# A change to a kernel

A Trainium2 kernel in Tile for eight cores. Each change is traced through the code before it is run; then its result is given, and at the end why.

## The inputs

From the reference program:

~~~python
D_MODEL = 2048
BATCH = 1
SEQ = 256
DEPTH = 1
N_MIXERS = 2
EPS = 1e-6
ML_HEADS = 8
ML_DQK = 128
ML_DV = 256
ML_CHUNK = 64
GATE_CAP = 15.0
SW_HEADS = 32
SW_KV_HEADS = 4
SW_HEAD_DIM = 64
SW_WINDOW = 128
SW_BLOCK = 128
D_FF = 5632
CONV_WIDTH = 3
kernel_name = "hybrid_mlstm_swa_convffn_adaln"
_drawn_inputs = setup_float32
def setup_float32(seed: int = 0) -> dict:
    key = jax.random.key(0)
    ks = jax.random.split(key, 24)
    D, F = D_MODEL, D_FF
    H = ML_HEADS
    ml_in = 2 * H * ML_DQK + 2 * H * ML_DV + 2 * H
    sw_in = (SW_HEADS + 2 * SW_KV_HEADS) * SW_HEAD_DIM
    def nrm(k, shape, scale):
        return jax.random.normal(k, shape, jnp.float32) * scale
    f_bias = jnp.linspace(3.0, 6.0, H, dtype=jnp.float32)
    gate_bias = jnp.concatenate([nrm(ks[4], (H,), 0.1), f_bias + nrm(ks[5], (H,), 0.1)])
    return {
        "x": nrm(ks[0], (BATCH, SEQ, D), 1.0),
        "c": nrm(ks[1], (BATCH, D), 1.0),
        "l0_w_mod": nrm(ks[2], (D, 6 * D), 0.5 * D ** -0.5),
        "l0_b_mod": nrm(ks[3], (6 * D,), 0.01),
        "l0_w_in": nrm(ks[6], (D, ml_in), D ** -0.5),
        "l0_gate_bias": gate_bias,
        "l0_h_norm": 1.0 + nrm(ks[7], (H * ML_DV,), 0.02),
        "l0_w_out": nrm(ks[8], (H * ML_DV, D), (H * ML_DV) ** -0.5),
        "l0_w_up": nrm(ks[9], (D, 2 * F), D ** -0.5),
        "l0_conv_w": nrm(ks[10], (CONV_WIDTH, 2 * F), CONV_WIDTH ** -0.5),
        "l0_conv_b": nrm(ks[11], (2 * F,), 0.01),
        "l0_w_down": nrm(ks[12], (F, D), F ** -0.5),
        "l1_w_mod": nrm(ks[13], (D, 6 * D), 0.5 * D ** -0.5),
        "l1_b_mod": nrm(ks[14], (6 * D,), 0.01),
        "l1_w_qkv": nrm(ks[15], (D, sw_in), D ** -0.5),
        "l1_q_norm": 1.0 + nrm(ks[16], (SW_HEAD_DIM,), 0.02),
        "l1_k_norm": 1.0 + nrm(ks[17], (SW_HEAD_DIM,), 0.02),
        "l1_sinks": nrm(ks[18], (SW_HEADS,), 1.0),
        "l1_w_out": nrm(ks[19], (SW_HEADS * SW_HEAD_DIM, D), (SW_HEADS * SW_HEAD_DIM) ** -0.5),
        "l1_w_up": nrm(ks[20], (D, 2 * F), D ** -0.5),
        "l1_conv_w": nrm(ks[21], (CONV_WIDTH, 2 * F), CONV_WIDTH ** -0.5),
        "l1_conv_b": nrm(ks[22], (2 * F,), 0.01),
        "l1_w_down": nrm(ks[23], (F, D), F ** -0.5),
    }
def setup_float32(seed=0):
    import zlib
    import numpy as np
    out = dict(_drawn_inputs(seed))
    spreads = {}
    factors = {'l0_b_mod': 4.938, 'l0_h_norm': 78.974, 'l0_conv_b': 87.613}
    for name, (base, spread) in spreads.items():
        noise = np.random.default_rng([zlib.crc32(name.encode()), seed]).standard_normal(out[name].shape)
        drawn = base * np.exp(spread * noise) if base else spread * noise
        out[name] = __import__('jax').numpy.asarray(drawn.astype(out[name].dtype))
    for name, factor in factors.items():
        out[name] = (out[name] * factor).astype(out[name].dtype)
    return out
def setup_inputs():
    return {k: jnp.asarray(v).astype(jnp.bfloat16) for k, v in setup_float32(0).items()}
~~~

## The kernel

This version passes the check below.

~~~python
import concourse.bass as bass
import concourse.tile as tile
from concourse import mybir
from concourse.libnrt import PhysicalAddress, get_dma_mask_from_physical, logical_to_physical_core_id
from concourse.masks import make_identity
BF = mybir.dt.bfloat16
F32 = mybir.dt.float32
ACT = mybir.ActivationFunctionType
ALU = mybir.AluOpType
D = 2048
S = 256
NH = 8
DK = 128
DV = 256
FF = 5632
FC = FF // 8
KT = D // 128
EPS = 1e-6
CAP = 15.0
GROUPS = [list(range(8))]
def input_shard_spec():
    return {}
def kernel(tc, ins, outs):
    nc = tc.nc
    with nc.allow_non_contiguous_dma(reason="per-core column slices"), nc.allow_low_precision(
        reason="bf16 operands"
    ):
        _body(tc, nc, ins, outs[0])
def _body(tc, nc, ins, out):
    x_d = ins["x"]
    w_mod = ins["l0_w_mod"]
    w_in = ins["l0_w_in"]
    w_out = ins["l0_w_out"]
    w_up = ins["l0_w_up"]
    w_down = ins["l0_w_down"]
    pe, act, dve, pool, sp = nc.tensor, nc.scalar, nc.vector, nc.gpsimd, nc.sync
    ET = mybir.EngineType
    with (
        tc.sbuf_pool(name="per", bufs=1) as per,
        tc.sbuf_pool(name="wk", bufs=2) as wk,
        tc.sbuf_pool(name="wmp", bufs=3) as wmp,
        tc.psum_pool(name="pm", bufs=5) as pm,
        tc.psum_pool(name="pt", bufs=3) as pt,
        tc.manual_schedule(engines={ET.PE, ET.Activation, ET.DVE, ET.Pool, ET.SP}),
    ):
        def P(shape, dt, name):
            return per.tile(shape, dt, name=name)
        ev0 = P([128, 8, 20], F32, "ev0")
        ev1 = [P([128, 8, 2, 128], BF, f"ev1_{h}") for h in range(2)]
        U = 129
        NU = 2 * U + 2
        ev2 = P([128, 2, 8, NU], BF, "ev2")
        PIECES = [(0, 0, 256), (1, 0, 128), (1, 128, 128)]
        ev3 = [P([128, 8, n], BF, f"ev3_{i}") for i, (_, _, n) in enumerate(PIECES)]
        ev4 = [P([128, 8, 256], BF, f"ev4_{t}") for t in range(2)]
        qkx = P([128, 3, S], BF, "qkx")
        shared = [ev0, qkx, *ev1, ev2, *ev3, *ev4]
        history = []
        last = [4]
        held = []
        def load(dst, src, depth=4):
            depth = last[0] = max(depth, last[0] - 1)
            i = sp.dma_start(out=dst, in_=src)
            while held:
                tc.add_manual_dep(i.ins, held.pop(), mybir.DependencyInfo(
                    mybir.DependencyClass.Sync, mybir.DependencyReason.DATA), reason="let an exchange go first")
            if len(history) >= depth:
                tc.add_manual_dep(i.ins, history[-depth], mybir.DependencyInfo(
                    mybir.DependencyClass.Sync, mybir.DependencyReason.DATA), reason="bounded load queue")
            history.append(i.ins.name)
        c16 = P([16, 128], BF, "c16")
        act.dma_start(out=c16[:], in_=ins["c"][0, :].rearrange("(k p) -> k p", p=128))
        xr = per.tile([128, 2, D], BF, name="xr", tag="big8")
        def load_x(t):
            for h in range(2):
                load(xr[:, t, h * 1024:(h + 1) * 1024], x_d[0, t * 128:(t + 1) * 128, h * 1024:(h + 1) * 1024])
        load_x(0)
        load_x(1)
        pid = nc.partition_id(engines=[ET.SP, ET.Pool, ET.DVE])
        act.preload_act_table_set("natural_log_exp_and_others")
        wmod_v = w_mod.rearrange("(k p) (s n) -> p k s n", p=128, s=6)
        def load_mod_part(w, seg, k, end, step):
            while k < end:
                n = KT - k if KT - k == 4 else step
                load(w[:, k:k + n, :], wmod_v[:, k:k + n, seg, bass.ds(pid * 256, 256)])
                k += n
        def load_mod(seg, step=4, end=KT):
            w = wmp.tile([128, KT, 256], BF, name=f"wm{seg}", tag="wm")
            load_mod_part(w, seg, 0, end, step)
            return w
        wsc1 = load_mod(1)
        wsh1 = load_mod(0)
        idb = P([128, 128], BF, "idb")
        make_identity(nc, idb[:])
        st = P([14, 128], BF, "st")
        pool.dma_start(out=st[0:12, :], in_=ins["l0_b_mod"].rearrange("(s n) -> s n", s=6)[:, bass.ds(pid * 256, 256)]
                       .rearrange("s (j p) -> s j p", p=128))
        pool.dma_start(out=st[12:14, :], in_=ins["l0_h_norm"][bass.ds(pid * 256, 256)].rearrange("(j p) -> j p", p=128))
        gb = P([128, 2], BF, "gb")
        pool.dma_start(out=gb[:], in_=ins["l0_gate_bias"].rearrange("(a h) -> a h", h=8)[:, bass.ds(pid, 1)]
                       .rearrange("a h -> (a h)").partition_broadcast(128))
        win_v = w_in.rearrange("(k p) n -> p k n", p=128)
        mine0 = P([128, 20], F32, "mine0")
        pool.dma_start(out=mine0[:, 4:20].bitcast(BF).rearrange("p (k n) -> p k n", k=2),
                       in_=win_v[:, bass.ds(pid * 2, 2), 6144:6160])
        xs = P([128, 2, 256], BF, "xs")
        for t in range(2):
            pool.tensor_copy(xs[:, t, :], xr[:, t, bass.ds(pid * 256, 256)])
        epst = P([128, 1], F32, "epst")
        dve.memset(epst[:], EPS)
        idf = P([128, 128], F32, "idf")
        make_identity(nc, idf[:])
        maskT = P([128, 128], BF, "maskT")
        dve.memset(maskT[:], 0.0)
        pool.affine_select(out=maskT[:], in_=maskT[:], compare_op=ALU.is_ge, fill=-30000.0,
                           base=0, pattern=[[1, 128]], channel_multiplier=-1)
        tri = P([128, 128], BF, "tri")
        dve.memset(tri[:], 1.0)
        pool.affine_select(out=tri[:], in_=tri[:], compare_op=ALU.is_ge, fill=0.0,
                           base=0, pattern=[[1, 128]], channel_multiplier=-1)
        zer = P([128, 512], BF, "zer")
        dve.memset(zer[:], 0.0)
        win = per.tile([128, KT * 784], BF, name="win", tag="win")
        wqk = win[:, KT * 16:KT * 272].rearrange("p (k n) -> p k n", k=KT)
        wv = win[:, KT * 272:KT * 528].rearrange("p (k n) -> p k n", k=KT)
        wo = win[:, KT * 528:KT * 784].rearrange("p (k n) -> p k n", k=KT)
        qk0 = (pid // 2) * 256 + (pid % 2) * 1024
        def load_qk(k0, k1):
            for k in range(k0, k1, 2):
                load(wqk[:, k:k + 2, :], win_v[:, k:k + 2, bass.ds(qk0, 256)], 7)
        load_qk(0, 10)
        wout = P([128, KT, 256], BF, "wout")
        wu = P([128, 2, KT, 512], BF, "wu")
        wuc = P([128, 2, KT, 256], BF, "wuc")
        wup_v = w_up.rearrange("(k p) (a n) -> p k a n", p=128, a=2)
        def load_up(c, a, chunks):
            for k, n in chunks:
                dst = wu[:, a, k:k + n, c * 256:(c + 1) * 256] if c < 2 else wuc[:, a, k:k + n, :]
                load(dst, wup_v[:, k:k + n, a, bass.ds(pid * FC + min(c * 256, FC - 256), 256)])
        wd = per.tile([128, 6, D], BF, name="wd", tag="win")
        def load_rest():
            for c in range(3):
                for a in range(2):
                    if c or a:
                        load_up(c, a, [(k, 4) for k in range(0, KT, 4)])
            for k in range(6):
                lo = 64 if k == 5 else 0
                for h in range(1 if lo else 2):
                    w = D if lo else D // 2
                    load(wd[lo:128, k, h * w:(h + 1) * w],
                         w_down[bass.ds(pid * FC + k * 128, 128 - lo), h * w:(h + 1) * w])
            return load_mod(5)
        v1 = P([128, 2, 256], BF, "v1")
        aT = P([128, 6, S], BF, "aT")
        onesb = P([128, 1], BF, "onesb")
        onesbb = P([128, 128], BF, "onesbb")
        negf = P([1, 128], BF, "negf")
        with tc.collective(replica_groups=GROUPS, shared_outs=[b[:] for b in shared], sems=14) as cc:
            sems = list(cc.sems)
            def exchange(dst, src, pattern, rearrange=False):
                sem = sems.pop(0)
                kw = dict(rearrange=pattern) if rearrange else dict(repeat=pattern)
                cc.remote_dma_broadcast_einops(dst, src, remote_sem=sem, **kw)
                cc.wait_inc(sem, 16, acquire=[dst])
            def point_to_point(target, dst, src, engines):
                sem = sems.pop(0)
                for arm in tc.SwitchCoreId([ET.Pool], n=512):
                    rank = arm.logical % 8
                    to = logical_to_physical_core_id(arm.logical - rank + target(rank), arm.node_id_4, trn_type="TRN2")
                    mask, n = 0, 0
                    for e in range(16):
                        if n < engines and get_dma_mask_from_physical(arm.pa.phys, to) >> e & 1:
                            mask, n = mask | 1 << e, n + 1
                    assert n == engines
                    pa = PhysicalAddress.from_phys(to, node_id=arm.node_id_4)
                    cc.remote_dma(dst(rank), src(rank), remote_sem=sem, pid=pa.pnc, routing_id=pa.rid, dma_engine_mask=mask)
                return sem
            pc = pt.tile([128, 16], BF, name="pc", tag="t")
            pe.transpose(pc[:], c16[:], idb[0:16, 0:16])
            ce = wk.tile([128, 16], F32, name="ce")
            act.activation(ce[:], pc[:], ACT.Exp, scale=-1.0)
            dve.tensor_scalar(ce[:], ce[:], 1.0, None, ALU.add)
            dve.reciprocal(ce[:], ce[:])
            sc = P([128, 16], BF, "sc")
            scf = P([128, 16], F32, "scf")
            dve.tensor_tensor(scf[:], ce[:], pc[:], ALU.mult)
            dve.tensor_copy(sc[:], scf[:])
            dve.memset(onesb[:], 1.0)
            dve.memset(onesbb[:], 1.0)
            dve.memset(negf[:], -1.0)
            dve.memset(aT[0:64, 5, :], 0.0)
            xnT = P([128, KT, S], BF, "xnT")
            def warm(n):
                pw = pt.tile([128, 512], F32, name="pw", tag="t")
                for _ in range(n):
                    pe.matmul(pw[:], idb[:], zer[:], start=True, stop=True)
            def gemv_start(w):
                ps = [pt.tile([128, 1], F32, name="pg", tag="t") for _ in range(2)]
                for g in range(4):
                    gemv_part(ps, w, g)
                return ps
            def gemv_part(ps, w, g):
                for j in range(2):
                    for k in range(4 * g, 4 * g + 4):
                        pe.matmul(ps[j][:], w[:, k, j * 128:(j + 1) * 128], sc[:, k:k + 1], start=k == 0, stop=k == KT - 1)
            def gemv_end(ps, dst, seg):
                for j in range(2):
                    b = cols[:, seg * 2 + j:seg * 2 + j + 1]
                    if j:
                        act.activation(dst[:, j:j + 1], ps[j][:], ACT.Identity, bias=b)
                    else:
                        i = dve.tensor_scalar(dst[:, j:j + 1], ps[j][:], b, None, ALU.add)
                return i.ins.name
            def gemv(w, dst, seg):
                ps = pt.tile([128, 2], F32, name="pg", tag="t")
                for j in range(2):
                    for k in range(KT):
                        pe.matmul(ps[:, j:j + 1], w[:, k, j * 128:(j + 1) * 128], sc[:, k:k + 1], start=k == 0, stop=k == KT - 1)
                dve.tensor_tensor(dst, ps[:], cols[:, seg * 2:seg * 2 + 2], ALU.add)
            def squares(t):
                ss = wk.tile([128, 2], F32, name="ss")
                for h in range(2):
                    junk = xnT[:, 12:16, :].rearrange("p k t -> p (k t)")
                    act.activation(junk, xr[:, t, h * 1024:(h + 1) * 1024], ACT.Square, accum_out=ss[:, h:h + 1])
                return ss
            def root(ss):
                s1 = wk.tile([128, 1], F32, name="s1")
                dve.tensor_tensor(s1[:], ss[:, 0:1], ss[:, 1:2], ALU.add)
                act.activation(s1[:], s1[:], ACT.Ln, scale=1.0 / D, bias=epst[:])
                act.activation(s1[:], s1[:], ACT.Exp, scale=-0.5)
                return s1
            def normalise(t, h, s1):
                dve.tensor_scalar(xr[:, t, h * 512:(h + 1) * 512], xr[:, t, h * 512:(h + 1) * 512], s1[:], None, ALU.mult)
            def trans(t, k):
                px = pt.tile([128, 4, 128], BF, name="px", tag="t")
                for i in range(4):
                    pe.transpose(px[:, i, :], xr[:, t, (k + i) * 128:(k + i + 1) * 128], idb[:])
                return px
            def evac_x(t, g, px, eng=dve):
                dst = xnT[:, 4 * g:4 * g + 4, t * 128:(t + 1) * 128]
                if eng is act:
                    act.activation(dst, px[:], ACT.Copy)
                else:
                    dve.tensor_copy(dst, px[:])
            cols = P([128, 14], F32, "cols")
            pst = pt.tile([128, 14], BF, name="pst", tag="t")
            warm(6)
            pe.transpose(pst[:], st[:], idb[0:14, 0:14])
            s1 = root(squares(0))
            dve.tensor_copy(cols[:], pst[:])
            dve.tensor_scalar(cols[:, 2:4], cols[:, 2:4], 1.0, None, ALU.add)
            dve.tensor_scalar(cols[:, 8:10], cols[:, 8:10], 1.0, None, ALU.add)
            ss1 = squares(1)
            for g in range(4):
                normalise(0, g, s1)
            pxs0 = []
            for g in range(4):
                pxs0.append(trans(0, 4 * g))
                if g == 2:
                    s1 = root(ss1)
                if g > 0:
                    evac_x(0, g - 1, pxs0[g - 1])
            for g in range(4):
                normalise(1, g, s1)
                if g == 0:
                    evac_x(0, 3, pxs0[3])
            pg0 = gemv_start(wsc1)
            pg1 = [pm.tile([128, 1], F32, name="pg", tag="m") for _ in range(2)]
            for g in range(3):
                evac_x(1, g, trans(1, 4 * g), act if g == 1 else dve)
                if g == 0:
                    gemv_end(pg0, mine0[:, 2:4], 1)
                gemv_part(pg1, wsh1, g)
            gemv_part(pg1, wsh1, 3)
            last_mod = gemv_end(pg1, mine0[:, 0:2], 0)
            evac_x(1, 3, trans(1, 12))
            warm(3)
            exchange(ev0[:], mine0[:], "R p f -> S p R f")
            held.append(last_mod)
            load_qk(10, KT)
            for k in range(0, KT, 4):
                load(wv[:, k:k + 4, :], win_v[:, k:k + 4, bass.ds(2048 + pid * 256, 256)])
            for k in range(0, KT, 4):
                load(wo[:, k:k + 4, :], win_v[:, k:k + 4, bass.ds(4096 + pid * 256, 256)])
            wout_v = w_out.rearrange("(k p) n -> p k n", p=128)
            for k, n in ((0, 3), (3, 3), (6, 3), (9, 3), (12, 4)):
                load(wout[:, k:k + n, :], wout_v[:, k:k + n, bass.ds(pid * 256, 256)], 5)
            wmg1 = load_mod(2)
            wsc2 = load_mod(4, 3, 12)
            ccol = P([44, 128], BF, "ccol")
            pool.memset(ccol[:], 0.0)
            for j in range(4):
                src = (ins["l0_conv_w"][j] if j < 3 else ins["l0_conv_b"]).rearrange("(a f) -> a f", a=2)
                r0 = j * 11
                pool.dma_start(out=ccol[r0:r0 + 10, :], in_=src[:, bass.ds(pid * FC, 640)].rearrange("a (t p) -> a t p", p=128))
                pool.dma_start(out=ccol[r0 + 10:r0 + 11, :], in_=src[:, bass.ds(pid * FC + 640, 64)])
            hmT = xnT
            def modulate(eng, dst, src, k):
                r, j = k // 2, k % 2
                if eng is act:
                    act.activation(dst, src, ACT.Identity, scale=ev0[:, r, 2 + j:3 + j], bias=ev0[:, r, j:j + 1])
                else:
                    eng.tensor_scalar(dst, src, ev0[:, r, 2 + j:3 + j], ev0[:, r, j:j + 1], ALU.mult, ALU.add)
            pgt = [pt.tile([128, 16], F32, name=f"pgt{t}", tag="t") for t in range(2)]
            pq = [pm.tile([128, S], F32, name=f"pq{a}", tag="m") for a in range(2)]
            for k in range(KT):
                modulate(act if k % 3 == 2 else dve, hmT[:, k, :], xnT[:, k, :], k)
                for t in range(2):
                    pe.matmul(pgt[t][:], hmT[:, k, t * 128:(t + 1) * 128], ev0[:, k // 2, 4 + k % 2 * 8:12 + k % 2 * 8].bitcast(BF), start=k == 0, stop=k == KT - 1)
                for a in range(2):
                    pe.matmul(pq[a][:], wqk[:, k, a * 128:(a + 1) * 128], hmT[:, k, :], start=k == 0, stop=k == KT - 1)
            gq = P([128, 2, 2], F32, "gq")
            for t in range(2):
                dve.tensor_tensor(gq[:, t, :], pgt[t][:].rearrange("p (a h) -> p a h", a=2)[:, :, bass.ds(pid, 1)]
                                  .rearrange("p a h -> p (a h)"), gb[:], ALU.add)
            act.activation(qkx[:, 0, :], pq[0][:], ACT.Copy, scale=DK ** -0.25)
            dve.tensor_scalar(qkx[:, 2, :], pq[1][:], DK ** -0.25, None, ALU.mult)
            swap = point_to_point(lambda rank: rank ^ 1, lambda rank: qkx[:, 1, :], lambda rank: qkx[:, 2 - 2 * (rank & 1), :], 16)
            cc.wait_inc(swap, 16, acquire=[qkx[:, 1, :]])
            pv = [pm.tile([128, 256], F32, name=f"pv{t}", tag="m") for t in range(2)]
            def v_proj(u0, u1):
                for k in range(2 * u0, 2 * u1):
                    for t in range(2):
                        pe.matmul(pv[t][:], hmT[:, k, t * 128:(t + 1) * 128], wv[:, k, :], start=k == 0, stop=k == KT - 1)
            v_proj(0, 4)
            gf = gq[:].rearrange("p t c -> p (t c)")
            ge = P([128, 4], F32, "ge")
            act.activation(ge[:], gf, ACT.Exp, scale=-2.0 / CAP)
            dve.tensor_scalar(ge[:], ge[:], 1.0, None, ALU.add)
            dve.reciprocal(ge[:], ge[:])
            gc = P([128, 2, 2], F32, "gc")
            dve.tensor_scalar(gc[:].rearrange("p t c -> p (t c)"), ge[:], 2 * CAP, -CAP, ALU.mult, ALU.add)
            ef = P([128, 2], F32, "ef")
            act.activation(ef[:], gc[:, :, 1], ACT.Exp, scale=-1.0)
            nlf = P([128, 2], F32, "nlf")
            act.activation(nlf[:], ef[:], ACT.Ln, bias=1.0)
            pcs = pt.tile([128, 2], F32, name="pcs", tag="t")
            nlp = P([128, 2, 2], BF, "nlp")
            dve.tensor_copy(nlp[:, 0, :], nlf[:])
            dve.tensor_tensor(nlp[:, 1, :], nlf[:], nlp[:, 0, :], ALU.subtract)
            for i in range(2):
                pe.matmul(pcs[:], tri[:], nlp[:, i, :], start=i == 0, stop=False)
            for i in range(2):
                pe.matmul(pcs[:, 1:2], onesbb[:], nlp[:, i, 0:1], start=False, stop=i == 1)
            acol = P([128, 2], F32, "acol")
            dve.tensor_tensor(acol[:], pcs[:], gc[:, :, 0], ALU.add)
            nF = P([128, 2], F32, "nF")
            dve.tensor_copy(nF[:], pcs[:])
            v_proj(4, 6)
            qT = P([128, S], BF, "qT")
            kT = P([128, S], BF, "kT")
            dve.tensor_copy(qT[:], qkx[:, bass.ds(pid % 2, 1), :].rearrange("p a t -> p (a t)"))
            dve.tensor_copy(kT[:], qkx[:, bass.ds(pid % 2 + 1, 1), :].rearrange("p a t -> p (a t)"))
            psc = pm.tile([128, 3, 128], F32, name="psc", tag="m")
            TS = ((0, 0), (1, 0), (1, 1))
            par = pt.tile([1, 256], F32, name="par", tag="t")
            for t in range(2):
                pe.transpose(par[:, t * 128:(t + 1) * 128], acol[:, t:t + 1], idf[:])
            mrow = P([1, 256], BF, "mrow")
            dve.tensor_tensor_scan(out=mrow[:], data0=zer[0:1, 0:256], data1=par[:], initial=0.0, op0=ALU.max, op1=ALU.max)
            v_proj(6, 7)
            for i, (t, s) in enumerate(TS):
                pe.matmul(psc[:, i, :], kT[:, s * 128:(s + 1) * 128], qT[:, t * 128:(t + 1) * 128], start=True, stop=True)
            v_proj(7, 8)
            for t in range(2):
                act.activation(v1[:, t, :], pv[t][:], ACT.Copy)
            dms = {}
            for t, s in TS:
                pdm = pt.tile([128, 128], F32, name="pdm", tag="t")
                if s == t:
                    pe.matmul(pdm[:], idb[:], maskT[:], start=True, stop=False)
                pe.matmul(pdm[:], negf[:], mrow[:, t * 128:(t + 1) * 128], start=s != t, stop=True)
                dm = P([128, 128], F32, f"dm{t}{s}")
                act.activation(dm[:], pdm[:], ACT.Exp, bias=acol[:, s:s + 1])
                dms[t, s] = dm
            po = [pm.tile([128, 2, 128], F32, name="po", tag="m")]
            def o_proj(t, u0, u1):
                for u in range(u0, u1):
                    j, k = u // KT, u % KT
                    pe.matmul(po[t][:, j, :], wo[:, k, j * 128:(j + 1) * 128], hmT[:, k, t * 128:(t + 1) * 128],
                              start=k == 0, stop=k == KT - 1)
            o_proj(0, 0, 8)
            pcl = pt.tile([128, 2, 2], BF, name="pcl", tag="t")
            for t in range(2):
                pe.transpose(pcl[:, t, 0:1], mrow[:, t * 128:(t + 1) * 128], idb[0:1, 0:1])
            ptl = {}
            for i, (t, s) in enumerate(TS):
                w = P([128, 128], BF, f"ptl{t}{s}")
                dve.tensor_tensor(w[:], dms[t, s][:], psc[:, i, :], ALU.mult)
                ptl[t, s] = w
            em = P([128, 2], F32, "em")
            dve.tensor_tensor(em[:], nF[:], pcl[:, :, 0], ALU.subtract)
            act.activation(em[:], em[:], ACT.Exp)
            o_proj(0, 8, 16)
            pn = [pm.tile([128, 256], F32, name=f"pn{t}", tag="m") for t in range(2)]
            pden = pt.tile([128, 2], F32, name="pden", tag="t")
            ssq = P([128, 2], F32, "ssq")
            for t in range(2):
                for s in range(t + 1):
                    pe.matmul(pden[:, t:t + 1], ptl[t, s][:], onesb[:], start=s == 0, stop=s == t)
            for t in range(2):
                for s in range(t + 1):
                    pe.matmul(pn[t][:], ptl[t, s][:], v1[:, s, :], start=s == 0, stop=s == t)
            o_proj(0, 16, 32)
            rd = P([128, 2], F32, "rd")
            dve.scalar_tensor_tensor(rd[:], pden[:], -1.0, em[:], ALU.mult, ALU.max)
            dve.tensor_tensor(rd[:], rd[:], pden[:], ALU.max)
            dve.scalar_tensor_tensor(rd[:], rd[:], EPS, rd[:], ALU.mult, ALU.mult)
            msq = P([128, 2], F32, "msq")
            def head_norm(t):
                jk = wk.tile([128, 256], BF, name="jk")
                act.activation(jk[:], pn[t][:], ACT.Square, accum_out=ssq[:, t:t + 1])
                act.activation(msq[:, t:t + 1], ssq[:, t:t + 1], ACT.Ln, scale=1.0 / DV, bias=rd[:, t:t + 1])
                act.activation(msq[:, t:t + 1], msq[:, t:t + 1], ACT.Exp, scale=-0.5)
                og = wk.tile([128, 256], BF, name="og")
                dve.tensor_scalar(og[:], pn[t][:], msq[:, t:t + 1], None, ALU.mult)
                return og
            last_turn = []
            def turn(og):
                pog = pt.tile([128, 2, 128], BF, name="pog", tag="t")
                for j in range(2):
                    pe.transpose(pog[:, j, :], og[:, j * 128:(j + 1) * 128], idb[:])
                w = wk.tile([128, 2, 128], BF, name="ogT")
                for j in range(2):
                    i = dve.tensor_scalar(w[:, j, :], pog[:, j, :], cols[:, 12 + j:13 + j], None, ALU.mult)
                last_turn.append(i.ins.name)
                return w
            def gate(t):
                eo = wk.tile([128, 2, 128], F32, name="eo")
                act.activation(eo[:], po[t][:], ACT.Exp, scale=-1.0)
                act.activation(eo[:], eo[:], ACT.Ln, bias=1.0)
                sg = wk.tile([128, 2, 128], BF, name="sgo")
                act.activation(sg[:], eo[:], ACT.Exp, scale=-1.0)
                return sg
            def send_o(t, ogT, sg):
                o1 = P([128, 2, 128], BF, f"o1_{t}")
                i = dve.tensor_tensor(o1[:], ogT[:], sg[:], ALU.mult)
                exchange(ev1[t][:], o1[:], "R p j f -> S p R j f")
                return i.ins.name
            xsT = P([128, 2, S], BF, "xsT")
            pxs = pt.tile([128, 2, S], BF, name="pxs", tag="t")
            for j in range(2):
                for t in range(2):
                    pe.transpose(pxs[:, j, t * 128:(t + 1) * 128], xs[:, t, j * 128:(j + 1) * 128], idb[:])
            po.append(pm.tile([128, 2, 128], F32, name="po", tag="m"))
            og0 = head_norm(0)
            sg0 = gate(0)
            o_proj(1, 0, 6)
            ogT0 = turn(og0)
            send_o(0, ogT0, sg0)
            held.append(last_turn[0])
            load_mod_part(wsc2, 4, 12, KT, 4)
            dve.tensor_copy(xsT[:], pxs[:])
            og1 = head_norm(1)
            g1 = P([128, 2], F32, "g1")
            sc2 = P([128, 2], F32, "sc2")
            o_proj(1, 6, 32)
            gemv(wmg1, g1[:], 2)
            ogT1 = turn(og1)
            sg1 = gate(1)
            held.append(send_o(1, ogT1, sg1))
            wsh2 = load_mod(3, 3)
            load_up(0, 0, [(0, 3), (3, 3)])
            ccols = P([128, 44], F32, "ccols")
            pcc = pt.tile([128, 44], BF, name="pcc", tag="t")
            pe.transpose(pcc[:], ccol[:], idb[0:44, 0:44])
            dve.tensor_copy(ccols[:], pcc[:])
            wsum = P([128, 11], F32, "wsum")
            dve.tensor_tensor(wsum[:], ccols[:, 0:11], ccols[:, 11:22], ALU.add)
            dve.tensor_tensor(wsum[:], wsum[:], ccols[:, 22:33], ALU.add)
            warm(1)
            def cw(tap, ft):
                return ccols[:, tap * 11 + ft:tap * 11 + ft + 1]
            x1T = [P([128, 2, 128], F32, f"x1T{t}") for t in range(2)]
            hf = [P([128, NU], BF, f"hf{t}") for t in range(2)]
            dve.memset(hf[0][:, 0:2 * U].rearrange("p (j n) -> p j n", j=2)[:, :, 128], 0.0)
            x1 = [P([128, 256], F32, f"x1_{t}") for t in range(2)]
            py = []
            def w_out_proj(t, j, k0=0, k1=KT):
                if j == 0 and k0 == 0:
                    py.append([pm.tile([128, 128], F32, name="py", tag="m") for _ in range(2)])
                for k in range(k0, k1):
                    pe.matmul(py[t][j][:], wout[:, k, j * 128:(j + 1) * 128], ev1[t][:, k // 2, k % 2, :],
                              start=k == 0, stop=k == KT - 1)
            def residual_sum(t):
                sq = wk.tile([128, 2, 128], BF, name="sq")
                prs = pt.tile([128, 1], F32, name="prs", tag="t")
                for j in range(2):
                    dve.scalar_tensor_tensor(x1T[t][:, j, :], py[t][j][:], g1[:, j:j + 1],
                                             xsT[:, j, t * 128:(t + 1) * 128], ALU.mult, ALU.add)
                    act.activation(sq[:, j, :], x1T[t][:, j, :], ACT.Square)
                sqs[t] = (sq, prs)
            sqs = {}
            def scale_hf(t):
                dve.tensor_scalar(hf[t][:, 0:128], x1T[t][:, 0, :], sc2[:, 0:1], None, ALU.mult)
                act.activation(hf[t][:, U:U + 128], x1T[t][:, 1, :], ACT.Copy, scale=sc2[:, 1:2])
            def send_hf(t):
                sq, prs = sqs[t]
                for j in range(2):
                    pe.matmul(prs[:], sq[:, j, :], onesb[:], start=j == 0, stop=j == 1)
                dve.tensor_copy(hf[t][:, 2 * U:2 * U + 1], prs[:])
                held.append(dve.tensor_tensor(hf[t][:, 2 * U + 1:2 * U + 2], prs[:], hf[t][:, 2 * U:2 * U + 1], ALU.subtract).ins.name)
                exchange(ev2[:, t], hf[t][:], "R p f -> S p R f")
            def residual(t):
                pxx = pt.tile([128, 256], F32, name="pxx", tag="t")
                for j in range(2):
                    pe.transpose(pxx[:, j * 128:(j + 1) * 128], x1T[t][:, j, :], idf[:])
                act.activation(x1[t][:], pxx[:], ACT.Copy)
            rb = P([128, S], F32, "rb")
            def rstd():
                tot = wk.tile([128, 2], F32, name="tot")
                dve.reduce_sum(tot[:], ev2[:, :, :, 2 * U:2 * U + 2], axis=mybir.AxisListType.XY)
                act.activation(tot[:], tot[:], ACT.Ln, scale=1.0 / D, bias=epst[:])
                act.activation(tot[:], tot[:], ACT.Exp, scale=-0.5)
                dg = wk.tile([128, 2, S], BF, name="dg", bufs=1)
                for t in range(2):
                    c = slice(t * 128, (t + 1) * 128)
                    dve.tensor_scalar(dg[:, 0, c], idf[:], tot[:, t:t + 1], None, ALU.mult)
                    dve.scalar_tensor_tensor(dg[:, 1, c], idf[:], tot[:, t:t + 1], dg[:, 0, c], ALU.mult, ALU.subtract)
                return dg
            def spread(dg):
                prb = pt.tile([128, S], F32, name="prb", tag="t")
                for i in range(2):
                    pe.matmul(prb[:], onesbb[:], dg[:, i, :], start=i == 0, stop=i == 1)
                act.activation(rb[:], prb[:], ACT.Copy)
            w_out_proj(0, 0)
            w_out_proj(0, 1)
            residual_sum(0)
            gemv(wsc2, sc2[:], 4)
            scale_hf(0)
            w_out_proj(1, 0, 0, 14)
            send_hf(0)
            load_up(0, 0, [(6, 3)])
            w_out_proj(1, 0, 14)
            w_out_proj(1, 1)
            residual_sum(1)
            gemv(wsh2, hf[1][:, 0:258].rearrange("p (j n) -> p j n", j=2)[:, :, 128], 3)
            scale_hf(1)
            send_hf(1)
            load_up(0, 0, [(9, 3), (12, 4)])
            wmg2 = load_rest()
            residual(0)
            residual(1)
            wux = P([128, KT, 2, 64], BF, "wux")
            zz = [P([128, 2 + S], BF, f"zz{ft}") for ft in range(11)]
            bs = P([128, 11], F32, "bs")
            pus = {}
            gates = {}
            acs = {}
            pool.memset(wd[0:64, 5, :], 0.0)
            def weights(ft, k):
                if ft == 10:
                    return wux[:, k].rearrange("p a n -> p (a n)")
                a, i = ft // 5, ft % 5
                return wu[:, a, k, i * 128:(i + 1) * 128] if i < 4 else wuc[:, a, k, 64:192]
            def mm_up(ft, k):
                pe.matmul(pus[ft][:], weights(ft, k), ev2[:, :, k // 2, (k % 2) * U:(k % 2) * U + U],
                          start=k == 0, stop=k == KT - 1)
            def mm_up_half(ft, t, k):
                pe.matmul(halves[ft][t][:], weights(ft, k), ev2[:, t, k // 2, (k % 2) * U:(k % 2) * U + U],
                          start=k == 0, stop=k == KT - 1)
            def new_up(ft, pool=pm):
                pus[ft] = pool.tile([128, 2, U], F32, name="pu", tag="m" if pool is pm else "t")
            halves = {}
            def evac(ft):
                z = zz[ft]
                if ft in halves:
                    for t in range(2):
                        dve.tensor_tensor(z[:, 2 + t * 128:130 + t * 128], halves[ft][t][:, 0:128],
                                          rb[:, t * 128:(t + 1) * 128], ALU.mult)
                    sh = halves[ft][1][:, 128:129]
                else:
                    dve.tensor_tensor(z[:, 2:258].rearrange("p (t n) -> p t n", t=2), pus[ft][:, :, 0:128],
                                      rb[:].rearrange("p (t n) -> p t n", t=2), ALU.mult)
                    sh = pus[ft][:, 1, 128:129]
                ac = wk.tile([128, S], F32, name="ac", bufs=4)
                acs[ft] = ac
                act.activation(bs[:, ft:ft + 1], sh, ACT.Identity, scale=wsum[:, ft:ft + 1], bias=cw(3, ft))
                act.activation(z[:, 0:2], sh.to_broadcast([128, 2]), ACT.Copy, scale=-1.0)
                act.activation(ac[:], z[:, 2:258], ACT.Identity, scale=cw(2, ft), bias=bs[:, ft:ft + 1])
            def tap(ft, i):
                z, ac = zz[ft], acs[ft]
                dve.scalar_tensor_tensor(ac[:], z[:, i:i + S], cw(i, ft), ac[:], ALU.mult, ALU.add)
            def gate_of(ft):
                r = slice(64, 128) if ft == 10 else slice(0, 128)
                sg = P([128, S], BF, f"sg{ft}")
                act.activation(sg[r, :], acs[ft][0:r.stop - r.start, :], ACT.Silu)
                gates[ft] = sg
            def product(ft):
                ac = acs[ft]
                if ft < 10:
                    dve.tensor_tensor(aT[:, ft - 5, :], gates[ft - 5][:], ac[:], ALU.mult)
                else:
                    dve.tensor_tensor(aT[64:128, 5, :], gates[10][64:128, :], ac[64:128, :], ALU.mult)
            convs = []
            products = []
            def finish_conv(between=lambda: None):
                ft = convs.pop(0) if convs else None
                if ft is not None:
                    tap(ft, 1)
                between()
                if ft is not None:
                    tap(ft, 0)
                    if ft < 5 or ft == 10:
                        gate_of(ft)
                while products:
                    product(products.pop(0))
                if ft is not None and ft >= 5:
                    products.append(ft)
            g2 = P([128, 2], F32, "g2")
            g2p = P([128, 2, 2], BF, "g2p")
            g2b = P([128, 256], F32, "g2b")
            def g2_gemv():
                gemv(wmg2, g2[:], 5)
                dve.tensor_copy(g2p[:, 0, :], g2[:])
                dve.tensor_tensor(g2p[:, 1, :], g2[:], g2p[:, 0, :], ALU.subtract)
            def g2_spread():
                pgb = pt.tile([128, 256], F32, name="pgb", tag="t")
                for j in range(2):
                    for i in range(2):
                        pe.matmul(pgb[:, j * 128:(j + 1) * 128], g2p[:, i, j:j + 1].to_broadcast([128, 128]), idb[:],
                                  start=i == 0, stop=i == 1)
                dve.tensor_copy(g2b[:], pgb[:])
            def extra(eng, a, k0, k1):
                for k in range(k0, k1, 4):
                    eng.tensor_copy(wux[:, k:k + 4, a], wuc[:, a, k:k + 4, 192:256])
            for ft in (0, 1):
                halves[ft] = [pm.tile([128, U], F32, name="pu", tag="m") for _ in range(2)]
            for t, k0, k1 in ((0, 0, 9), (1, 0, 9), (0, 9, 12), (1, 9, 12), (0, 12, 16), (1, 12, 16)):
                if (t, k0) == (0, 9):
                    dg = rstd()
                    act.preload_act_table_set("silu_and_others")
                for k in range(k0, k1):
                    for ft in (0, 1):
                        mm_up_half(ft, t, k)
            for ft in (5, 6):
                new_up(ft, pt)
            for k in range(KT):
                for ft in (5, 6):
                    mm_up(ft, k)
                if k == 1:
                    spread(dg)
            for ft in (0, 1):
                evac(ft)
                convs.append(ft)
            finish_conv()
            finish_conv()
            for ft in (5, 6):
                evac(ft)
                convs.append(ft)
            finish_conv()
            for ft in (2, 3, 7, 8, 4, 9, 10):
                if ft == 4:
                    extra(pool, 0, 0, 16)
                if ft == 9:
                    extra(dve, 1, 0, 16)
                new_up(ft)
                for k in range(KT):
                    mm_up(ft, k)
                finish_conv(lambda: evac(ft))
                convs.append(ft)
            while convs or products:
                finish_conv()
            part_ = per.tile([128, 2 * D], BF, name="part", tag="big8")
            part, o = [], 0
            for _, _, n in PIECES:
                part.append(part_[:, o:o + 8 * n].rearrange("p (s c) -> p s c", s=8))
                o += 8 * n
            KD = [0, 1, 2, 3, 4, 5]
            def down_bank(t, b, ks, pd):
                for k in ks:
                    rhs = wd[:, k, :].rearrange("p (s c) -> p s c", s=8)[:, :, b * 64:(b + 1) * 64]
                    pe.matmul(pd[:].rearrange("p (s c) -> p s c", s=8), aT[:, k, t * 128:(t + 1) * 128], rhs,
                              start=k == KD[0], stop=k == KD[-1])
            def down_out(t, b, pd, eng):
                i = 0 if t == 0 else 1 + b // 2
                dst = part[i][:, :, b * 64 - PIECES[i][1]:b * 64 - PIECES[i][1] + 64]
                src = pd[:].rearrange("p (s c) -> p s c", s=8)
                if eng is act:
                    act.activation(dst, src, ACT.Copy)
                else:
                    dve.tensor_copy(dst, src)
            def send_part(i):
                exchange(ev3[i][:], part[i], "R p S f -> S p R f", rearrange=True)
            def final_sum(i):
                n = PIECES[i][2]
                if i < 2:
                    f = wk.tile([128, n], F32, name="f0", bufs=1)
                    dve.reduce_sum(f[:], ev3[i][:].rearrange("p r f -> p f r"), axis=mybir.AxisListType.X)
                else:
                    f = pt.tile([128, n], F32, name="pf", tag="t")
                    for r in range(8):
                        pe.matmul(f[:], idb[:], ev3[i][:, r, :], start=r == 0, stop=r == 7)
                return f
            fin = [P([128, 256], BF, f"fin{t}") for t in range(2)]
            def final_part(i, f):
                t, c, n = PIECES[i]
                f1 = wk.tile([128, 256], F32, name="f1")
                dve.tensor_tensor(f1[:, 0:n], f[:], g2b[:, c:c + n], ALU.mult)
                dve.tensor_tensor(fin[t][:, c:c + n], f1[:, 0:n], x1[t][:, c:c + n], ALU.add)
            banks = [pm.tile([128, 512], F32, name="pd", tag="m") for _ in range(4)]
            for k in KD:
                for b in range(4):
                    down_bank(0, b, [k], banks[b])
            for b in range(4):
                down_out(0, b, banks[b], act if b % 2 else dve)
            send_part(0)
            def store(t, arrived=lambda: None):
                with tc.If(pid == 0):
                    arrived()
                    sp.dma_start(out=out[0, t * 128:(t + 1) * 128, :], in_=ev4[t][:].rearrange("p r f -> p (r f)"))
            for b in range(4):
                pd = pm.tile([128, 512], F32, name="pd", tag="m")
                down_bank(1, b, KD, pd)
                down_out(1, b, pd, act)
                if b == 0:
                    g2_gemv()
                if b == 1:
                    send_part(1)
                    s0 = final_sum(0)
                    g2_spread()
                    final_part(0, s0)
                if b == 2:
                    exchange(ev4[0][:], fin[0][:], "R p f -> S p R f")
                if b == 3:
                    send_part(2)
            store(0)
            final_part(1, final_sum(1))
            arrivals = []
            def send_out(c, n):
                sem = point_to_point(lambda rank: 0, lambda rank: ev4[1][:, rank, c:c + n],
                                     lambda rank: fin[1][:, c:c + n], 8)
                arrivals.append((sem, ev4[1][:, :, c:c + n]))
            send_out(0, 128)
            final_part(2, final_sum(2))
            send_out(128, 128)
            store(1, lambda: [cc.wait_inc(sem, 64, acquire=[dst]) for sem, dst in arrivals])
~~~

## The check

Each version is built for the chip and then run in the instruction-level simulator with its race detector on. The run must end, and the outputs must be finite and agree with the reference within bounds. A version can fail by a data race, a semaphore race, a deadlock, NaN or inf, wrong values, a read of memory that it has not written, or a refusal by the build. The simulator fills memory that was never written with NaN and refuses most reads of bytes that still belong to an earlier tile. Tile gives a tile its slot at its first write; tiles of one tag take their slots in the order in which the code first writes them, while other ready work may be reordered; a deadlock over slots is found when the kernel is built. The race detector takes semaphore waits and drains, with what follows from them, as order. Queue order serves between TensorE's matmuls and transposes, except in the row-tile case below; on another engine it does not order a compute instruction's write after an earlier compute instruction's read, whatever the distance. It also counts as data races, when nothing orders them, two engines on one PSUM bank and 32-partition quadrant, reads included; two matmuls from different row tiles of one tiling mode into one bank and quadrant; and two Pool instructions in which different Q7 cores both read or both write the same 16 partitions, the cores being counted from each operand's start partition. A wait on an engine's compute instruction covers its earlier compute instructions. Most reads of SBUF or PSUM bytes last written under another tensor's name are refused, padding included.

## Change 1, to the kernel above

~~~diff
--- before.py
+++ after.py
@@ -216,7 +216,7 @@
                 for j in range(2):
                     for k in range(KT):
                         pe.matmul(ps[:, j:j + 1], w[:, k, j * 128:(j + 1) * 128], sc[:, k:k + 1], start=k == 0, stop=k == KT - 1)
-                dve.tensor_tensor(dst, ps[:], cols[:, seg * 2:seg * 2 + 2], ALU.add)
+                return dve.tensor_tensor(dst, ps[:], cols[:, seg * 2:seg * 2 + 2], ALU.add).ins.name
             def squares(t):
                 ss = wk.tile([128, 2], F32, name="ss")
                 for h in range(2):
@@ -459,8 +459,7 @@
             ogT1 = turn(og1)
             sg1 = gate(1)
             held.append(send_o(1, ogT1, sg1))
-            wsh2 = load_mod(3, 3)
-            load_up(0, 0, [(0, 3), (3, 3)])
+            wsh2 = load_mod(3, 4, 8)
             ccols = P([128, 44], F32, "ccols")
             pcc = pt.tile([128, 44], BF, name="pcc", tag="t")
             pe.transpose(pcc[:], ccol[:], idb[0:44, 0:44])
@@ -494,12 +493,13 @@
             def scale_hf(t):
                 dve.tensor_scalar(hf[t][:, 0:128], x1T[t][:, 0, :], sc2[:, 0:1], None, ALU.mult)
                 act.activation(hf[t][:, U:U + 128], x1T[t][:, 1, :], ACT.Copy, scale=sc2[:, 1:2])
-            def send_hf(t):
+            def squares_sum(t):
                 sq, prs = sqs[t]
                 for j in range(2):
                     pe.matmul(prs[:], sq[:, j, :], onesb[:], start=j == 0, stop=j == 1)
-                dve.tensor_copy(hf[t][:, 2 * U:2 * U + 1], prs[:])
-                held.append(dve.tensor_tensor(hf[t][:, 2 * U + 1:2 * U + 2], prs[:], hf[t][:, 2 * U:2 * U + 1], ALU.subtract).ins.name)
+                return dve.tensor_copy(hf[t][:, 2 * U:2 * U + 2].bitcast(F32), prs[:]).ins.name
+            def send_hf(t, after):
+                held.append(after)
                 exchange(ev2[:, t], hf[t][:], "R p f -> S p R f")
             def residual(t):
                 pxx = pt.tile([128, 256], F32, name="pxx", tag="t")
@@ -509,7 +509,7 @@
             rb = P([128, S], F32, "rb")
             def rstd():
                 tot = wk.tile([128, 2], F32, name="tot")
-                dve.reduce_sum(tot[:], ev2[:, :, :, 2 * U:2 * U + 2], axis=mybir.AxisListType.XY)
+                dve.reduce_sum(tot[:], ev2[:, :, :, 2 * U:2 * U + 2].bitcast(F32), axis=mybir.AxisListType.XY)
                 act.activation(tot[:], tot[:], ACT.Ln, scale=1.0 / D, bias=epst[:])
                 act.activation(tot[:], tot[:], ACT.Exp, scale=-0.5)
                 dg = wk.tile([128, 2, S], BF, name="dg", bufs=1)
@@ -528,19 +528,20 @@
             residual_sum(0)
             gemv(wsc2, sc2[:], 4)
             scale_hf(0)
-            w_out_proj(1, 0, 0, 14)
-            send_hf(0)
-            load_up(0, 0, [(6, 3)])
-            w_out_proj(1, 0, 14)
+            send_hf(0, squares_sum(0))
+            load_mod_part(wsh2, 3, 8, KT, 4)
+            load_up(0, 0, [(0, 4), (4, 4), (8, 4)])
+            w_out_proj(1, 0)
             w_out_proj(1, 1)
             residual_sum(1)
-            gemv(wsh2, hf[1][:, 0:258].rearrange("p (j n) -> p j n", j=2)[:, :, 128], 3)
             scale_hf(1)
-            send_hf(1)
-            load_up(0, 0, [(9, 3), (12, 4)])
+            residual(0)
+            squares_sum(1)
+            residual(1)
+            warm(4)
+            send_hf(1, gemv(wsh2, hf[1][:, 0:258].rearrange("p (j n) -> p j n", j=2)[:, :, 128], 3))
+            load_up(0, 0, [(12, 4)])
             wmg2 = load_rest()
-            residual(0)
-            residual(1)
             wux = P([128, KT, 2, 64], BF, "wux")
             zz = [P([128, 2 + S], BF, f"zz{ft}") for ft in range(11)]
             bs = P([128, 11], F32, "bs")
@@ -626,8 +627,8 @@
                     eng.tensor_copy(wux[:, k:k + 4, a], wuc[:, a, k:k + 4, 192:256])
             for ft in (0, 1):
                 halves[ft] = [pm.tile([128, U], F32, name="pu", tag="m") for _ in range(2)]
-            for t, k0, k1 in ((0, 0, 9), (1, 0, 9), (0, 9, 12), (1, 9, 12), (0, 12, 16), (1, 12, 16)):
-                if (t, k0) == (0, 9):
+            for t, k0, k1 in ((0, 0, 12), (1, 0, 12), (0, 12, 16), (1, 12, 16)):
+                if (t, k0) == (0, 12):
                     dg = rstd()
                     act.preload_act_table_set("silu_and_others")
                 for k in range(k0, k1):
~~~

### Trace

1. The hunks in order.
 - `gemv` returns the name of its final DVE `tensor_tensor`.
 - `load_mod(3, 3)` becomes `load_mod(3, 4, 8)`; the first two `load_up(0, 0, ...)` chunks leave (tag `wm`, `wu`).
 - `send_hf` splits into `squares_sum` and `send_hf(t, after)`; columns 258:260 of `hf[t]` become one F32.
 - `rstd` reads `ev2[..., 258:260]` as F32.
 - The middle block is reordered: `send_hf(0)` earlier, the rest of `wsh2` and `wu` loaded after it, `residual` and `warm(4)` moved before `gemv(wsh2)` (tag `t` in PSUM).
 - The half-tile loop splits at 12 rather than 9.

2. Are the weights still complete? `load_mod(3, 4, 8)` runs k = 0 and 4 with n = 4, covering 0..7. `load_mod_part(wsh2, 3, 8, KT, 4)` runs k = 8 and k = 12 (there `KT - k == 4`, n = 4), covering 8..15. The argument order `(w, seg, k, end, step)` matches, and seg 3 is the segment that `gemv(..., 3)` biases. For `wu[:, 0, :, 0:256]` the chunks are (0,4), (4,4), (8,4), (12,4), which sum to 16; the old ones were 3+3+3+3+4. Every k that `mm_up_half` reads for ft 0 and 1 is written.

3. Does tag `wm` still rotate over its three buffers? First writes go `wsc1`, `wsh1`, `wmg1`, `wsc2`, `wsh2`, `wmg2`. `wsh2` takes the slot of `wsh1`, last read in the early GEMV; `wmg2` takes that of `wmg1`, read by `gemv(wmg1, ...)` before the second send. Both reads stand in PE program order ahead of anything that waits for these loads.

4. Can the held names close a cycle? After `send_hf(0, squares_sum(0))` the next SP load, k = 8 of `wsh2`, waits for the DVE copy of `prs`. That copy follows `residual_sum(0)`, `gemv(wsc2)` and `scale_hf(0)`. These need `wout`, `ev1[0]` and `wsc2`, all issued earlier on SP; the tail of `wsc2` was held only by `last_turn[0]`. The second hold makes load (12,4) wait for the add of `gemv(wsh2)`, whose k = 8..15 loads stand earlier on SP. `w_out_proj(1, ...)` needs `ev1[1]`, sent before the first `wsh2` load. No instruction waits on a later load. In `load`, the depth dependency always points back in `history`. The graph runs forward only.

5. Does PSUM tag `t`, three buffers, still turn over? First writes now go: `pg` (wsc2), `prs` 0, `pxx` 0, `prs` 1, `pxx` 1, `pw`, `pg` (wsh2), later `pu` 5 and 6. `prs` 1 is created in `residual_sum(1)` but first written after `pxx` 0, and the slot comes at the first write. `prs` 1 takes the slot of `pg`, freed by the add into `sc2`. `pxx` 1 takes that of `prs` 0, freed by the F32 copy. `pw` takes that of `pxx` 0, freed by the ACT copy into `x1[0]`, or that of `prs` 1, freed by the DVE copy of `prs`. The second `pg` takes the other of these two. On ACT the `x1[0]` copy stands behind `scale_hf(1)`, which needs only `sc2` and `x1T[1]`. Each release depends on work earlier in code, so there is no slot cycle. Tag `m` keeps its order: `py` pairs, then four halves.

6. Are the F32 operands legal? U = 129, so 2U = 258 and the byte offset is 516, a multiple of 4. The Trainium skill page on SBUF asks that an operand start at a multiple of its element size. For `ev2` the row is NU = 260 bf16, 520 bytes, 130 fp32 words; t steps 8 · 130 words. The view [128, 2, 8, 2] becomes [128, 2, 8, 1], and reducing XY leaves [128, 2], the shape of `tot`. `prs` is [128, 1] fp32 and the target view [128, 1]. The previous sum of a high and a low bf16 is now the single fp32 value, so the arithmetic agrees.

7. Is every column of `hf[t]` written before its broadcast? Columns 0:128 by DVE, 129:257 by ACT, 258:260 by the copy, and 128 and 257 by the memset for t = 0 or by `gemv(wsh2)` for t = 1. That rearranged view has shape [128, 2] at stride 129, hitting 128 and 257. `exchange(ev2[:, 1], hf[1][:])` is traced after the GEMV, so the tracked dependencies include all four writers, on two engines. Nothing writes `hf` afterwards.

8. Could the low half of the fp32 word matter? The broadcast moves it as bf16. The 128 × 8 × 2 sums have nearly arbitrary low halves, and a bf16 exponent of all ones occurs in about one of 256 patterns, so some words may look like NaN while in transit. Who reads them as bf16? `mm_up` and `mm_up_half` read `(k % 2) * U` for U columns, thus 0..257. `rstd` reads 258:260 as F32, where the value is finite. This remote DMA is a copy and no arithmetic touches it. Only a finiteness test on the copied bf16 itself could object; the printed lines show none. This remains a residual risk, not a found fault.

9. Does moving the residuals race? `residual(0)` reads `x1T[0]` and writes `x1[0]`; its readers come in `final_part`. `squares_sum(1)` reads `sq` of t = 1 after the ACT squares, tracked; `sq` has two buffers and t = 0 was read earlier. `warm(4)` writes its own bank, which no one reads, with `idb` and `zer` constant. `prs` has one matmul group per bank, `start` at j = 0.

10. Does the loop split at 12 cover k? The tuples give t = 0: 0..11, 12..15 and the same for t = 1. `start` at k = 0 and `stop` at 15 stay one per bank, and each half has its own tile. `rstd` runs before `spread(dg)`, and `ev2` carries an acquire for both t. The number and order of semaphores popped is unchanged.

11. Weighing. Steps 2 to 5 and 9 to 10 find order and slots closed. The riskiest new access is the F32 view of `ev2`, closed by `dve.tensor_copy(hf[t][:, 2 * U:2 * U + 2].bitcast(F32), prs[:])`, which writes those four bytes at an aligned offset before each exchange. The remaining doubt is a NaN-looking half word in transit. A pass is expected.

Verdict before the run: it passes the check (chance of passing: 75 in 100).

### Result

The version produced NaN or inf.

~~~text
concourse.bass_interp.WorkerFailure: Worker process crashed during simulation: 3 (exit code 1), 5 (exit code 1), 6 (exit code 1), 7 (exit code 1), 8 (exit code 1)
Worker 3 raised bass_rust.NonfiniteError: hf0_1287 has 1 nan elements, 0.0030048076923076925%
(The other workers' errors are in this exception's `raised`, and on stderr.)
~~~

## Trying a fix

Step 8's residual risk is the fault: on worker 3 the F32 copy left one NaN-looking half in `hf0_1287`. One of 128*260 = 33280 bf16 elements is 0.0030048 percent. The repair must keep both halves finite as bf16, so the rounded sum and its remainder return, in `squares_sum` and `rstd`.

~~~diff
--- before.py
+++ after.py
@@ -498,5 +498,6 @@
                 for j in range(2):
                     pe.matmul(prs[:], sq[:, j, :], onesb[:], start=j == 0, stop=j == 1)
-                return dve.tensor_copy(hf[t][:, 2 * U:2 * U + 2].bitcast(F32), prs[:]).ins.name
+                dve.tensor_copy(hf[t][:, 2 * U:2 * U + 1], prs[:])
+                return dve.tensor_tensor(hf[t][:, 2 * U + 1:2 * U + 2], prs[:], hf[t][:, 2 * U:2 * U + 1], ALU.subtract).ins.name
             def send_hf(t, after):
                 held.append(after)
@@ -510,5 +511,5 @@
             def rstd():
                 tot = wk.tile([128, 2], F32, name="tot")
-                dve.reduce_sum(tot[:], ev2[:, :, :, 2 * U:2 * U + 2].bitcast(F32), axis=mybir.AxisListType.XY)
+                dve.reduce_sum(tot[:], ev2[:, :, :, 2 * U:2 * U + 2], axis=mybir.AxisListType.XY)
                 act.activation(tot[:], tot[:], ACT.Ln, scale=1.0 / D, bias=epst[:])
                 act.activation(tot[:], tot[:], ACT.Exp, scale=-0.5)
~~~

Columns 258 and 259 now hold two ordinary bf16 numbers, a rounded positive sum and a small remainder, so the send meets no NaN pattern. `rstd` adds both, as the passing kernel did. The subtraction also reads `prs`, and its name is the one held; tag `t` still turns over, since the subtraction stands earlier in code than the tile that next takes the slot. The reordered middle and the split at 12 have not run beyond the old failure; by the trace their slots and order close, and a hidden fault is unlikely. Chance of passing: 89 in 100.

The patched version passed the check.

The patched version passes, so the check finds no second fault behind the first. It was not run on a chip. The patch cures the fault by sending finite values, and gives up the change's F32 sum. "must keep both halves finite as bf16" is too strict: declaring and sending the tile as F32, as `mine0` is, would by the code keep its words finite too. "its name is the one held" holds for t = 0; for t = 1 the GEMV's add is held.

## Why change 1 failed

The check refuses "NaN or inf", and judges the tile as bf16, the dtype in which it is declared and sent, as the message's count shows. Before the change a rounded sum and its remainder, both true bf16 values, kept those columns finite.

By the code only the checker objects, and a chip would meet no fault: the transfer has equal dtypes on both sides, a plain copy, the matmuls read only columns 0 to 257, and `rstd` reads the failing version's word as F32 (not run).

The trace in hindsight. Step 8 reached the place and the odds, then said "Only a finiteness test on the copied bf16 itself could object; the printed lines show none." It took a test that is not printed for one that is not made, although the check lists "NaN or inf" as a failure of its own, beside its demand that the outputs be finite.

It also left its own numbers unmultiplied: 128 × 8 × 2 = 2048 words over 256 gives about eight suspicious halves, so the event was close to certain rather than residual. The dtype of `exchange(ev2[:, t], hf[t][:], ...)` stood in the unchanged line, and `mine0`, declared F32 with bf16 pairs inside and sent as F32, showed a packing whose words stay finite.

Step 6 proved alignment and shapes and said nothing of the dtype in which the send names the bytes. Step 11 carried the doubt forward as a 75% pass. It also called the F32 view of `ev2` the riskiest new access, when that was the bf16 send of `hf[t]`, and named as its closing the very `dve.tensor_copy` that puts the fp32 word into the bf16 tile.

The slot and coverage findings of steps 2, 3, 5 and 10 hold, and the patched version's pass bears them out. The order found in step 4 holds too, though it lists `ev1[0]` among the things issued on SP, and an `exchange`, not an SP load, brings it. Step 1 calls `warm(4)` moved, but the diff adds it.

To carry over. When a change packs an fp32 value into a bf16 tile, check in which dtype each later read or send names those bytes, and, where the low bits are close to arbitrary, multiply the one-in-256 chance of a nonfinite low half by the number of words.
